# A change to a kernel

A Trainium2 kernel in raw Bass. Each change is traced through the code before it is run; then its result is given, and at the end why.

## The inputs

From the reference program:

~~~python
D_MODEL = 1024
BATCH = 1
SEQ = 1024
DEPTH = 2
DEC_BATCH = 8
DEC_SEQ = 8
PAST_LEN = 1024
PAGE_SIZE = 128
HEAD_DIM = 64
A_HEADS = 16
A_KV_HEADS = 4
A_GROUP = A_HEADS // A_KV_HEADS
A_WINDOW = 128
A_Q_W = A_HEADS * HEAD_DIM
A_KV_W = A_KV_HEADS * HEAD_DIM
A_QKV_WIDTH = A_Q_W + 2 * A_KV_W
B_SLOTS = 8
B_PATTERNS = ((128, 1), (512, 4), (2048, 16))
B_N_GROUPS = len(B_PATTERNS)
B_HEADS = B_N_GROUPS * B_SLOTS
B_MAX_WINDOW = max(w for w, _ in B_PATTERNS)
D_FF = -(-8 * D_MODEL // (3 * 256)) * 256
N_A_LAYERS = DEPTH // 2
N_B_LAYERS = DEPTH - N_A_LAYERS
BLOCK = 128
EPS = 1e-6
NEG = -1e30
kernel_name = 'yoco_swa_sink_dilated_decode_step'
_drawn_inputs = setup_inputs
def setup_inputs(seed: int = 0) -> dict:
    key = jax.random.key(seed)
    ks = jax.random.split(key, 18)
    wa = min(A_WINDOW, PAST_LEN)
    wb = min(B_MAX_WINDOW, PAST_LEN)
    def nrm(k, shape, scale=1.0):
        return scale * jax.random.normal(k, shape, jnp.float32)
    return {
        'x_prompt': nrm(ks[0], (BATCH, SEQ, D_MODEL)),
        'x_sample': nrm(ks[1], (DEC_BATCH, DEC_SEQ, D_MODEL)),
        'cache_a_k': nrm(ks[2], (N_A_LAYERS, DEC_BATCH, wa, A_KV_HEADS, HEAD_DIM)),
        'cache_a_v': nrm(ks[3], (N_A_LAYERS, DEC_BATCH, wa, A_KV_HEADS, HEAD_DIM)),
        'cache_b_k': nrm(ks[4], (DEC_BATCH, wb, B_SLOTS, HEAD_DIM)),
        'cache_b_v': nrm(ks[5], (DEC_BATCH, wb, B_SLOTS, HEAD_DIM)),
        'g_attn': 1.0 + nrm(ks[6], (DEPTH, D_MODEL), 0.05),
        'g_ffn': 1.0 + nrm(ks[7], (DEPTH, D_MODEL), 0.05),
        'w_qkv_a': nrm(ks[8], (N_A_LAYERS, D_MODEL, A_QKV_WIDTH), D_MODEL ** -0.5),
        'sinks_a': nrm(ks[9], (N_A_LAYERS, A_HEADS), 0.5),
        'w_o_a': nrm(ks[10], (N_A_LAYERS, A_Q_W, D_MODEL), A_Q_W ** -0.5),
        'g_kv': 1.0 + nrm(ks[11], (D_MODEL,), 0.05),
        'w_kv_s': nrm(ks[12], (D_MODEL, 2 * B_SLOTS * HEAD_DIM), D_MODEL ** -0.5),
        'w_q_b': nrm(ks[13], (N_B_LAYERS, D_MODEL, B_HEADS * HEAD_DIM), D_MODEL ** -0.5),
        'w_o_b': nrm(ks[14], (N_B_LAYERS, B_SLOTS * HEAD_DIM, D_MODEL), (B_SLOTS * HEAD_DIM) ** -0.5),
        'w_gate_up': nrm(ks[15], (DEPTH, D_MODEL, 2 * D_FF), D_MODEL ** -0.5),
        'w_down': nrm(ks[16], (DEPTH, D_FF, D_MODEL), D_FF ** -0.5),
        'g_final': 1.0 + nrm(ks[17], (D_MODEL,), 0.05),
    }
def setup_inputs(seed=0):
    import zlib
    import numpy as np
    out = dict(_drawn_inputs(seed))
    spreads = {}
    factors = {}
    for name, (base, spread) in spreads.items():
        noise = np.random.default_rng([zlib.crc32(name.encode()), seed]).standard_normal(out[name].shape)
        drawn = base * np.exp(spread * noise) if base else spread * noise
        out[name] = __import__('jax').numpy.asarray(drawn.astype(out[name].dtype))
    for name, factor in factors.items():
        out[name] = (out[name] * factor).astype(out[name].dtype)
    return out
~~~

## The kernel

This version passes the check below. Parts that the changes do not touch are left out, as marked.

~~~python
import numpy as np
import concourse.bass as bass
from concourse import mybir
from concourse.alu_op_type import AluOpType as ALU
F32 = mybir.dt.float32
F32R = mybir.dt.float32r
ACT = mybir.ActivationFunctionType
P = 128
DM = 1024
SEQ = 1024
NEWB, NEWT = 8, 8
NEW = NEWB * NEWT
TOK = SEQ + NEW
KT = DM // P
# ... lines 15 to 19 left out
DFF = -(-8 * DM // (3 * 256)) * 256
# ... lines 21 to 24 left out
SCALE = HD ** -0.5
UNSCALE = 1.0 / SCALE
CH = ((0, 384), (384, 384), (768, TOK - 768))
MT = -(-TOK // P)
FCH = (6, 6, 5, 5)
UROW = B_SLOTS * HD + 2 * B_SLOTS
# ... lines 31 to 37 stand in the diff
    out = [("kA", 2, KT), ("vA", 2, KT), ("qA", 8, KT), ("oA", 8, KT)]
    for l in range(2):
        if l == 1:
            out += [("kB", 4, KT), ("vB", 4, KT), ("qB", 12, KT), ("oB", 8, 4)]
        for c, n in enumerate(FCH):
            out += [(f"gu{l}{c}", 2 * n, KT), (f"dn{l}{c}", 8, n)]
    return out
class Plan:
    def __init__(self):
        self.first, self.groups, self.count, self.depth, self.order = {}, {}, {}, {}, []
        self.scaled = {}
        s = g = z = 0
        for name, n, nk in phases():
            self.first[name], self.groups[name], self.count[name], self.depth[name] = s, g, n, nk
            self.order.append(name)
            s += n
            self.scaled[name] = z
            z += n if name[:2] not in ("oA", "oB", "dn") else 0
            g += 0 if name[0] == "v" else n // 2
    def end(self, name):
        return self.first[name] + self.count[name]
    def next(self, name):
        at = self.order.index(name) + 1
# ... lines 61 to 63 left out
PLAN = Plan()
def program(nc, t):
    from contextlib import ExitStack
    ctx = ExitStack()
    with ctx:
        base = [16512]
        def at(name, shape, off, dt=F32):
            return nc.alloc_sbuf_tensor_at(name, shape, dt, offset=off)
# ... lines 72 to 76 left out
        XT = at("XT", [P, KT * TOK], take(KT * W4))
        o_xh, o_xl = take(KT * W4 + 256), take(KT * W4 + 256)
        XH = at("XH", [P, KT * TOK + 64], o_xh, F32R)
# ... lines 80 to 84 left out
        IDN = at("IDN", [P, P], take(512))
        ONES = at("ONES", [P, P], take(512))
        GAIN = at("GAIN", [P, 6 * KT], take(4 * 6 * KT))
# ... lines 88 to 90 left out
        STD = at("STD", [P, MT], take(64))
        RST = at("RST", [P, MT], take(64))
        EPSB = at("EPSB", [P, 1], take(4))
        SM = at("SM", [P, 96], take(384))
        R = base[0]
        assert R + 80000 <= 229344, R
        HH = at("HH", [P, FCH[0] * TOK], R, F32R)
        HL = at("HL", [P, FCH[0] * TOK], R + FCH[0] * W4, F32R)
        GT = at("GT", [P, TOK], R + 52224)
        HT = at("HT", [P, TOK], R + 56576)
# ... lines 101 to 107 stand in the diff
        TABA = at("TABA", [P, 16, 256], R + 50688)
        QNA = at("QNA", [P, 8, NEW], R + 67072)
        QNS = at("QNS", [P, 2, NEWB, 32], R + 69120)
        STG = at("STG", [P, 16, P], R + 71680)
        SB = at("SB", [P, 4, 2, 256], o_wh)
        PT = at("PT", [P, 2, 512], o_wl)
        OSB = at("OSB", [P, 2, 512], o_wl + 4096)
        KCA = at("KCA", [P, NEWB, 2, P], R)
        VCA = at("VCA", [P, NEWB, 256], R + 8192)
        PSA = at("PSA", [P, NEWB, 192], R + 16384)
        PTA = at("PTA", [P, NEWB, P], R + 22528)
        PTN = at("PTN", [P, NEWB, P], R + 26624)
        TSA = at("TSA", [P, P + 120], R + 30720)
        QB = at("QB", [P, 12 * SEQ], R)
        KB = at("KB", [P, 4 * SEQ], R + 49152)
        QNB = at("QNB", [P, 12, NEW], R + 65536)
        KNB = at("KNB", [P, 4, NEW], R + 68608)
        VNB = at("VNB", [P, 512], R + 69632)
        VST = at("VST", [P, MT, 512], R)
        WH2 = at("WH2", [P, 2, KT * P], R + 18432, F32R)
        WL2 = at("WL2", [P, 2, KT * P], R + 26624, F32R)
        VG = [at("VG0", [P, 8, 512], o_xh), at("VG1", [P, 8, 512], o_xh + 16384)]
        KP = [at("KP4", [P, 4 * SEQ], o_xl), at("KP16", [P, 4 * SEQ], o_xl + 16384)]
        TAB = [at("TAB1", [P, 8, 256], o_raw), at("TAB4", [P, 8, 256], R), at("TAB16", [P, 8, P], R + 8192)]
        UST = [at("UST0", [P, UROW], o_xh + 32768), at("UST1", [P, UROW], o_xl + 32768)]
        KC = at("KC", [P, 2, 4, KEPT], R + 12288)
        VC = at("VC", [P, 2, 6, 512], R + 36864)
        SQN = at("SQN", [P, NG, 4, 32], o_xl)
        TSB = at("TSB", [P, R16 + R4 + R1], o_xl + 1536)
        TSN = at("TSN", [P, NG, NEW], R + 79872)
        TSW = at("TSW", [P, NG, 120], o_xl + 6144)
        PSB = at("PSB", [P, 2, SCOLS], o_xl + 7584)
        PTS = at("PTS", [P, 7, P], o_xl + 18336)
        OM = at("OM", [P, 512], o_xl + 21920)
        OS = at("OS", [P, P], o_xl + 34400)
        PNB = at("PNB", [P, KEPT + NEW], o_xl + 23968)
# ... lines 144 to 150 stand in the diff
            kc0 kc1 vc0 vc1 tsb sb_tab sb_stage sb_zero sb_s sb_ttr sb_exp sb_p sb_tr sb_evA sb_evD sb_pv sb_os sb_otr sb_oh sb_ol
# ... lines 152 to 157 stand in the diff
            return ((PS[:, 3 * j:3 * j + 2, 0:384], 0, 768), (PS[:, 3 * j + 2:3 * j + 3, 0:CH[2][1]], 768, CH[2][1]))
        def like(ap, j_cols):
            return ap.rearrange("p (c n) -> p c n", c=2 if j_cols == 768 else 1)
        def loop(eng, lo, hi, body):
            if hi - lo == 1:
# ... lines 163 to 166 left out
        def groups_done(eng, name):
            for j in range(2):
                eng.wait_ge(S[f"free{j}"], PLAN.groups[name] + PLAN.count[name] // 2)
        def keys_of(b):
            w = t["bk_in"]
            w = w[b] if isinstance(b, int) else w[ds(b, 1)].rearrange("b f k -> (b f) k")
            return w.rearrange("(c p) k -> p c k", p=P)[:, :, 0:KEPT]
        def values_of(b):
            w = t["bv_in"]
            w = w[b] if isinstance(b, int) else w[ds(b, 1)].rearrange("b k d -> (b k) d")
# ... lines 177 to 183 left out
        def store_u(sp, body0, dst, g, lo=0, hi=4):
# ... lines 185 to 196 left out
        def store_q(n, j, r):
            q = QB[:, n * SEQ:(n + 1) * SEQ].rearrange("p (r i) -> p r i", r=r)
            for c, w in ((0, 384), (1, 384), (2, 256)):
                src = PS[:, 3 * j + c, 0:w].rearrange("p (i r) -> p r i", r=r)
                rb = RB[:, 384 * c:384 * c + w].rearrange("p (i r) -> p r i", r=r)
                nc.vector.tensor_tensor(q[:, :, 384 * c // r:(384 * c + w) // r], src, rb, ALU.mult)
            nc.vector.tensor_tensor(QNB[:, n, :], PS[:, 3 * j + 2, 256:320], RB[:, SEQ:TOK], ALU.mult).then_inc(S[f"free{j}"], 1)
# ... lines 204 to 211 left out
        def v_phase(eng, s, which, dst, is_act):
            for m in range(0 if is_act else 1, MT, 2):
                if m == MT - 1:
                    eng.wait_ge(S["slab"], s + 2)
                else:
                    eng.wait_ge(S["vps"], (MT - 1) * which + m + 1)
                if is_act:
                    nc.scalar.activation(dst(m), PS[:, v_bank(which, m), 0:256], ACT.Copy, scale=RST[:, m:m + 1]).then_inc(S["vev_act"], 1)
                else:
                    nc.vector.tensor_scalar(dst(m), PS[:, v_bank(which, m), 0:256], RST[:, m:m + 1], None, ALU.mult).then_inc(S["vev_dve"], 1)
        def raw_count(s, j):
            return (s - j) // 2 + 1 if isinstance(s, int) else (s - j + 2) // 2
        PLAN_S = [0, 4, 7, 11, 14]
        PLAN_H = [[1, 7, 13, 18], [23, 29, 35, 40]]
        @block.sync
        def _(sp):
            def slab(s, j, nk, src):
# ... lines 229 to 239 left out
            sp.dma_start(GAIN[:], t["gains"]).then_inc(S["gain"], 16)
            slabs("kA", t["w_kA"])
            for k in range(KT):
                sp.dma_start(XT[:, k * TOK:(k + 1) * TOK], t["xT"][k]).then_inc(xin[k], 16)
            sp.dma_start(IDN[:], t["ident"]).then_inc(S["const"], 16)
            slabs("vA", t["w_vA"])
            sp.wait_ge(S["sqs"], KT)
# ... lines 247 to 263 left out
            sp.wait_ge(S["wl"], PLAN.end("qB"))
            sp.dma_start(TAB[0][:], t["tabB1"]).then_inc(S["tab1"], 16)
            sp.wait_ge(S["slab"], PLAN.end("qB"))
# ... lines 267 to 300 left out
            def merge_load(b, j):
                src = t["u"][:, ds(b * P, P), :].rearrange("g p d -> p g d")
# ... lines 303 to 311 left out
                    sp.dma_start(VC[:, j], values_of(b)).then_inc(S[f"vc{j}"], 16)
                    sp.wait_ge(S["m_om"], b - 1)
                    merge_load(b, j)
            loop(sp, 1, 4, sample_loads)
            slabs("oB", t["w_oB"])
            for c in range(len(FCH)):
# ... lines 318 to 332 stand in the diff
            sp.wait_ge(S["rows_out"], 16 * 5)
        @block.gpsimd
        def _(pool):
            nc.gpsimd.memset(EPSB[:], EPS).then_inc(S["eps"], 1)
            nc.gpsimd.memset(SQS[:, TOK:], 0.0).then_inc(S["pad"], 1)
            nc.gpsimd.memset(ONES[:], 1.0).then_inc(S["ones"], 1)
            pool.wait_ge(S["gain"], 16)
            def scale(name, gain, lo=0, hi=None):
                s0, n = PLAN.first[name], PLAN.count[name]
                def pair(i):
                    for j in range(2):
# ... lines 344 to 346 left out
                        g = GAIN[:, gain * KT:(gain + 1) * KT].unsqueeze(2).to_broadcast([P, KT, P])
                        nc.gpsimd.tensor_tensor(w, w, g, ALU.mult).then_inc(S["scaled"], 1)
                loop(pool, lo, n // 2 if hi is None else hi, pair)
            scale("kA", 0)
            scale("vA", 0)
            scale("qA", 0, 0, 1)
# ... lines 353 to 371 left out
            pool.dma_start(t["avN"][P:P + NEW], VA[0:NEW, 8, :]).then_inc(S["rows_out"], 16)
# ... lines 373 to 389 left out
            pool.dma_start(t["bv"][SEQ:TOK], VST[0:NEW, 8, :]).then_inc(S["vst_out"], 16)
# ... lines 391 to 397 left out
            def reorder(p, x):
                r = PATTERNS[1 + x][1]
                nc.gpsimd.tensor_copy(KP[x][:, ds(p * SEQ, SEQ)].rearrange("p (r i) -> p r i", r=r),
                                      KB[:, ds(p * SEQ, SEQ)].rearrange("p (i r) -> p r i", r=r)).then_inc(S["kperm"], 1)
# ... lines 402 to 411 left out
            pool.wait_ge(S["slab"], PLAN.end("qB"))
# ... lines 413 to 428 left out
            def merge(b, j, staged):
                pool.wait_ge(S["sb_stage"], 2 * staged)
                pool.wait_ge(S["m_c"], b + 1)
                c = SM[:, 64:88].unsqueeze(2).to_broadcast([P, 24, HD])
                for g in range(NG):
                    u = MG[j][:, g, 0:512].rearrange("p (h d) -> p h d", h=8)
                    nc.gpsimd.tensor_tensor(u, u, c[:, 8 * g:8 * g + 8, :], ALU.mult).then_inc(S["m_add"], 1)
                pool.wait_ge(S["m_add"], 4 * b + 3)
                nc.gpsimd.tensor_tensor(MG[j][:, 0, 0:512], MG[j][:, 0, 0:512], MG[j][:, 1, 0:512], ALU.add).then_inc(S["m_add"], 1)
# ... lines 438 to 440 left out
                nc.gpsimd.tensor_tensor(OM[:], MG[j][:, 0, 0:512], MG[j][:, 2, 0:512], ALU.add).then_inc(S["m_om"], 1)
# ... lines 442 to 449 left out
                sample(2 * i + 2, False, 2 * i + 1)
                merge(2 * i + 1, 1, 2 * i + 3)
            loop(pool, 1, 3, pair)
            sample(7, False, 6)
            merge(6, 0, 8)
# ... lines 455 to 463 stand in the diff
            def split_hi(name, x, j, to=WH, after=2):
                s, nk = PLAN.first[name] + x, PLAN.depth[name]
                if not (isinstance(s, int) and s < 2):
                    act.wait_ge(S["slab"], s + 1 - after)
                if name[:2] in ("oA", "oB", "dn"):
                    act.wait_ge(S[f"raw{j}"], 16 * raw_count(s, j))
                else:
                    act.wait_ge(S["scaled"], PLAN.scaled[name] + x + 1)
                nc.scalar.copy(to[:, j, 0:nk * P], RAW[:, j, 0:nk * P]).then_inc(S["wh"], 1)
            def t_phase(name, evac, prefetch=True):
                s0, n = PLAN.first[name], PLAN.count[name]
                def pair(i, last=False):
                    for j in range(2):
                        if not last:
                            split_hi(name, 2 * i + j + 2, j)
                        elif prefetch and PLAN.next(name):
                            split_hi(PLAN.next(name), j, j)
                        if evac:
                            evac(i, j, s0 + 2 * i + j)
                loop(act, 0, n // 2 - 1, pair)
                pair(n // 2 - 1, True)
# ... lines 485 to 487 left out
            def squares(norm, k, j):
                q = KT * norm + k
                if not (isinstance(k, int) and q < 2):
                    act.wait_ge(S["sqs"], q - 1)
                nc.scalar.activation(SQ[:, j, :], XT[:, ds(k * TOK, TOK)], ACT.Square).then_inc(S["sq"], 1)
            def high(k):
                nc.scalar.copy(XH[:, ds(k * TOK, TOK)], XT[:, ds(k * TOK, TOK)]).then_inc(S["xh"], 1)
            def after_o(norm, name):
                act.wait_ge(S["slab"], PLAN.end(name))
                for k in range(KT - 1):
                    high(k)
                act.wait_ge(S["free1"], PLAN.groups[name] + KT // 2)
                high(KT - 1)
                squares(norm, KT - 1, 1)
            def roots(norm, columns=False):
                for c, (a, w) in enumerate(CH):
                    act.wait_ge(S["sums"], PLAN_S[norm] + c + 1)
                    nc.scalar.activation(RB[:, a:a + w], PS[:, 6 + c % 2, 0:w], ACT.Sqrt, bias=EPSB[:],
                                         scale=1.0 / DM).then_inc(S["std"], 1)
                if columns:
                    act.wait_ge(S["sums"], PLAN_S[norm] + 4)
                    nc.scalar.activation(STD[:], PS[:, 7, 0:MT], ACT.Sqrt, bias=EPSB[:], scale=1.0 / DM).then_inc(S["std"], 1)
# ... lines 510 to 514 left out
            act.wait_ge(S["eps"], 1)
            roots(0, True)
            t_phase("kA", None)
            act.wait_ge(S["rb"], 4)
# ... lines 519 to 521 left out
            def attention(units0, n_bodies, peel, widths, finish):
                def exp_unit(i, u, w):
                    U = units0 + 8 * i + u
                    act.wait_ge(S["ttr"], U + 1)
                    for kk in range(2):
                        h = 2 * u + kk
                        ins = nc.scalar.activation(SB[:, u % 4, kk, 0:w], SB[:, u % 4, kk, 0:w], ACT.Exp,
                                                   bias=SM[:, h:h + 1], scale=-1.0, accum_out=SM[:, 16 + h:17 + h])
                    ins.then_inc(S["exp"], 1)
                def evac(i, u, w):
# ... lines 532 to 535 left out
                    nc.scalar.copy(PT[:, 1, 0:2 * w], PS[:, 3, 0:2 * w]).then_inc(S["pev1"], 1)
# ... lines 537 to 552 left out
            def finish_a(i, prev, st, cur):
# ... lines 554 to 556 left out
                def hi(b, h):
                    act.wait_ge(S["otr"], 2 * b + h + 1)
                    dst = XH[:, 0:KT * TOK].rearrange("p (k n) -> p k n", k=KT)[:, 4 * h:4 * h + 4, ds(b * P, P)]
                    nc.scalar.copy(dst, PS[:, 6 + h, :].rearrange("p (k n) -> p k n", k=4)).then_inc(S["ohi"], 1)
# ... lines 561 to 568 left out
            act.wait_ge(S["slab"], PLAN.end("qA"))
            attention(0, 8, 1, lambda u, first: P if first else 256, finish_a)
            act.wait_ge(S["tsa"], 32)
            for b in range(NEWB):
                act.wait_ge(S["sa_ttr"], 2 * b + 2)
                nc.scalar.activation(PSA[:, b, :], PSA[:, b, :], ACT.Exp, bias=SM[:, b:b + 1], scale=-1.0,
                                     accum_out=SM[:, 16 + b:17 + b]).then_inc(S["sa_exp"], 1)
            nc.scalar.activation(SM[:, 32:40], SM[:, 0:8], ACT.Exp, bias=SINKS[:, 0:1]).then_inc(S["sa_es"], 1)
            for q in range(2):
                act.wait_ge(S["sa_tr"], q + 1)
                nc.scalar.copy(PTA[:, 4 * q:4 * q + 4, :], PS[:, 2 + q, :].rearrange("p (b n) -> p b n", b=4)).then_inc(S["sa_evA"], 1)
            for a in range(2):
                act.wait_ge(S["sa_pv"], a + 1)
                for kk in range(2):
# ... lines 583 to 588 stand in the diff
                    if not split and isinstance(k, int) and k == KT - 1:
                        return
                    act.wait_ge(S[f"free{j}"], PLAN.groups[name] + i + 1)
# ... lines 592 to 597 stand in the diff
            t_phase("oA", evac_sq(1, "oA"))
            after_o(1, "oA")
            roots(1)
            act.wait_ge(S["rows_out"], 48)
            def ffn(l):
                for c, nf in enumerate(FCH):
                    h0, fill0 = PLAN_H[l][c], PLAN.groups[f"gu{l}{c}"]
                    def evac_gu(i, j, s, h0=h0, fill0=fill0):
                        if j == 0:
                            act.wait_ge(S["free0"], fill0 + i + 1)
                            nc.scalar.activation(GT[:], GT[:], ACT.Silu).then_inc(S["silu"], 1)
                        else:
                            act.wait_ge(S["free1"], fill0 + i + 1)
                            nc.scalar.copy(HH[:, ds(i * TOK, TOK)], HT[:]).then_inc(S["hh"], 1)
# ... lines 612 to 620 stand in the diff
            roots(2, True)
            t_phase("kB", None)
            act.wait_ge(S["rb"], PLAN_S[2] + 4)
            for j in range(2):
                split_hi("vB", 2 + j, j, WH2, 4)
# ... lines 626 to 629 left out
            t_phase("qB", None, prefetch=False)
            act.wait_ge(S["slab"], PLAN.end("qB"))
            for g in range(NG):
                attention(64 + 32 * g, 4, int(g == 0), widths_b(g), None)
            def sample(b, j):
                act.wait_ge(S["sb_ttr"], 4 * b + 4)
                nc.scalar.activation(PSB[:, j, :], PSB[:, j, :], ACT.Exp, bias=SM[:, 3:4], scale=-1.0,
# ... lines 637 to 640 left out
            def sample_keys(b):
# ... lines 642 to 644 left out
                nc.scalar.copy(PTS[:, 0:4, :], PS[:, 5, :].rearrange("p (c n) -> p c n", c=4)).then_inc(S["sb_evA"], 1)
            def sample_out(b):
# ... lines 647 to 649 left out
                nc.scalar.copy(OS[:], PS[:, 7, 0:P]).then_inc(S["sb_os"], 1)
                act.wait_ge(S["sb_otr"], b + 1)
                for kk in range(2):
                    src = PS[64 * kk:64 * kk + 64, 2, 0:P].rearrange("p (a n) -> p a n", a=4)[:, :, 8 * kk:8 * kk + 8]
                    dst = XH[64 * kk:64 * kk + 64, 0:4 * TOK].rearrange("p (k n) -> p k n", k=4)[:, :, ds(SEQ + b * NEWT, NEWT)]
                    nc.scalar.copy(dst, src).then_inc(S["sb_oh"], 1)
            def merge_out(b):
                act.wait_ge(S["m_tr"], b + 1)
                dst = XH[:, 0:4 * TOK].rearrange("p (k n) -> p k n", k=4)[:, :, ds(b * P, P)]
                nc.scalar.copy(dst, PS[:, 0, :].rearrange("p (k n) -> p k n", k=4)).then_inc(S["m_hi"], 1)
# ... lines 660 to 675 left out
            batch(8, 0)
            merge_out(7)
            act.wait_ge(S["rows_out"], 80)
            start("oB")
            t_phase("oB", evac_sq(3, "oB"))
# ... lines 681 to 692 stand in the diff
                dve.wait_ge(S["wh"], s + 1)
                nc.vector.tensor_tensor(lo[:, j, 0:nk * P], RAW[:, j, 0:nk * P], hi[:, j, 0:nk * P].bitcast(F32),
                                        ALU.subtract).then_inc(S["wl"], 1)
            def t_phase(name, evac, prefetch=True, peel=False):
                s0, n, nk = PLAN.first[name], PLAN.count[name], PLAN.depth[name]
                def pair(i, last=False):
                    for j in range(2):
                        s = s0 + 2 * i + j
                        if not last:
                            split_lo(s + 2, j, nk)
                        elif prefetch and PLAN.next_depth(name):
                            split_lo(s + 2, j, PLAN.next_depth(name))
                        if evac:
                            evac(i, j, s)
                if peel:
                    pair(0)
                loop(dve, int(peel), n // 2 - 1, pair)
                pair(n // 2 - 1, True)
# ... lines 711 to 713 left out
            def low(x, k, j=None):
                dve.wait_ge(S["xh"], KT * x + k + 1)
                nc.vector.tensor_tensor(XL[:, ds(k * TOK, TOK)], XT[:, ds(k * TOK, TOK)],
                                        XH[:, ds(k * TOK, TOK)].bitcast(F32), ALU.subtract).then_inc(S["xn"], 1)
            def add_squares(norm, k, j):
                dve.wait_ge(S["sq"], KT * norm + k + 1)
                if isinstance(k, int) and k == 0:
                    if norm:
                        dve.wait_ge(S["sums"], PLAN_S[norm])
                    nc.vector.tensor_copy(SQS[:, 0:TOK], SQ[:, 0, :]).then_inc(S["sqs"], 1)
                else:
                    dve.wait_ge(S["sqs"], KT * norm + k)
                    nc.vector.tensor_tensor(SQS[:, 0:TOK], SQS[:, 0:TOK], SQ[:, j, :], ALU.add).then_inc(S["sqs"], 1)
            def rstd(norm, columns=False):
                for c, (a, w) in enumerate(CH):
                    dve.wait_ge(S["std"], PLAN_S[norm] + c + 1)
                    nc.vector.reciprocal(RB[:, a:a + w], RB[:, a:a + w]).then_inc(S["rb"], 1)
                if columns:
                    dve.wait_ge(S["std"], PLAN_S[norm] + 4)
                    nc.vector.reciprocal(RST[:], STD[:]).then_inc(S["rb"], 1)
                dve.wait_ge(S["rb"], PLAN_S[norm] + 3 + columns)
# ... lines 735 to 745 left out
            def evac_kA(i, j, s):
                dve.wait_ge(S["slab"], s + 1)
# ... lines 748 to 753 left out
            def evac_rows(dst, new):
                def evac(i, j, s):
                    dve.wait_ge(S["slab"], s + 1)
# ... lines 757 to 759 left out
                    times_rms(new[:, ds(n, 1), :].rearrange("p a n -> p (a n)"), j, SEQ, NEW).then_inc(S[f"free{j}"], 1)
                return evac
            t_phase("qA", evac_rows(QA, QNA), prefetch=False)
            def attention(units0, n_bodies, peel, widths, table, loaded, init, stats, stats_read, norm, extra):
                first_of_all = lambda i: i == 0 and units0 in (0, 64)
                def scores(i, u, w):
# ... lines 766 to 773 left out
                    for kk in range(2):
                        h = 2 * u + kk
                        ins = nc.vector.tensor_tensor_reduce(
                            out=SB[:, u % 4, kk, 0:w], in0=PS[:, u % 2, kk * w:(kk + 1) * w], in1=table(u, kk, w),
                            scale=-SCALE, scalar=init(h), op0=ALU.add, op1=ALU.min, accum_out=SM[:, h:h + 1])
# ... lines 779 to 809 left out
            def stats_a(b, h):
                dve.wait_ge(S["esink"], 2 * b + h + 1)
                lo = 8 * h
                nc.vector.tensor_tensor(SM[:, 64 + lo:72 + lo], SM[:, 16 + lo:24 + lo], SM[:, 48 + lo:56 + lo], ALU.add).then_inc(S["rl"], 1)
                dve.wait_ge(S["rl"], 4 * b + 2 * h + 1)
                nc.vector.reciprocal(SM[:, 80 + lo:88 + lo], SM[:, 64 + lo:72 + lo]).then_inc(S["rl"], 1)
            def norm_a(b, h):
# ... lines 817 to 821 left out
                nc.vector.tensor_tensor(OSB[:, h, :].rearrange("p (a d) -> p a d", a=8),
                                        PS[:, 4 + h, :].rearrange("p (a d) -> p a d", a=8),
                                        SM[:, 80 + lo:88 + lo].unsqueeze(2).to_broadcast([P, 8, HD]),
                                        ALU.mult).then_inc(S[f"onorm{h}"], 1)
            def extra_a(i, prev, st, cur):
# ... lines 827 to 831 left out
                def lo_part(b, h):
                    dve.wait_ge(S["ohi"], 2 * b + h + 1)
                    xl = XL[:, 0:KT * TOK].rearrange("p (k n) -> p k n", k=KT)[:, 4 * h:4 * h + 4, ds(b * P, P)]
                    xh = XH[:, 0:KT * TOK].rearrange("p (k n) -> p k n", k=KT)[:, 4 * h:4 * h + 4, ds(b * P, P)]
                    nc.vector.tensor_tensor(xl, PS[:, 6 + h, :].rearrange("p (k n) -> p k n", k=4),
                                            xh.bitcast(F32), ALU.subtract).then_inc(S["olo"], 1)
# ... lines 838 to 846 left out
            nc.vector.tensor_scalar(NSINK[:], SINK[:], -1.0, None, ALU.mult).then_inc(S["nsink"], 1)
            dve.wait_ge(S["nsink"], 1)
            dve.wait_ge(S["slab"], PLAN.end("qA"))
# ... lines 850 to 853 left out
            nc.vector.tensor_scalar(SINKS[:, 1:2], SINKS[:, 0:1], -1.0, None, ALU.mult).then_inc(S["nsink"], 1)
# ... lines 855 to 859 left out
            for b in range(NEWB):
# ... lines 861 to 866 left out
                nc.vector.tensor_tensor_reduce(out=PSA[:, b, P:192], in0=PS[:, b % 2, P:192], in1=TSA[:, w0:w0 + 64],
                                               scale=-SCALE, scalar=SM[:, 8 + b:9 + b], op0=ALU.add, op1=ALU.min,
                                               accum_out=SM[:, b:b + 1]).then_inc(S["sa_ttr"], 1)
            dve.wait_ge(S["sa_es"], 1)
            nc.vector.tensor_tensor(SM[:, 40:48], SM[:, 16:24], SM[:, 32:40], ALU.add).then_inc(S["sa_p"], 1)
            dve.wait_ge(S["sa_p"], 1)
            nc.vector.reciprocal(SM[:, 48:56], SM[:, 40:48]).then_inc(S["sa_p"], 1)
            dve.wait_ge(S["sa_p"], 2)
            nc.vector.tensor_tensor(PSA[:], PSA[:], SM[:, 48:56].unsqueeze(2).to_broadcast([P, NEWB, 192]),
                                    ALU.mult).then_inc(S["sa_p"], 1)
# ... lines 877 to 879 left out
            for a in range(2):
                for kk in range(2):
                    dve.wait_ge(S["sa_out"], 2 * a + kk + 1)
                    src = PS[64 * kk:64 * kk + 64, 6 + a, :].rearrange("p (b k g i) -> p k g b i", b=8, k=2, g=4)[:, kk]
                    xh, xl = (X[64 * kk:64 * kk + 64, 0:KT * TOK].rearrange("p (k n) -> p k n", k=KT)[:, 4 * a:4 * a + 4, SEQ:TOK]
                              .rearrange("p g (b i) -> p g b i", b=8) for X in (XH, XL))
                    nc.vector.tensor_tensor(xl, src, xh.bitcast(F32), ALU.subtract).then_inc(S["sa_outlo"], 1)
            def add_residual(n, j, s):
                dve.wait_ge(S["slab"], s + 1)
# ... lines 889 to 892 left out
            def evac_res(norm=None, split=False, late=False):
                def evac(i, j, s):
                    n = 2 * i + j
                    if late and isinstance(n, int) and n == KT - 1:
                        return
                    add_residual(n, j, s)
                    if norm is not None and not (isinstance(n, int) and n == 0):
                        add_squares(norm, n - 1, 1 - j)
                        if split:
                            low(norm, n - 1)
                return evac
            def after_o(norm, name):
                dve.wait_ge(S["slab"], PLAN.end(name))
# ... lines 906 to 914 left out
            t_phase("oA", evac_res(1, late=True), peel=True)
            after_o(1, "oA")
            rstd(1)
            dve.wait_ge(S["rows_out"], 48)
            def ffn(l):
                for c, nf in enumerate(FCH):
                    h0, fill0 = PLAN_H[l][c], PLAN.groups[f"gu{l}{c}"]
                    def evac_gu(i, j, s, h0=h0, fill0=fill0):
                        dve.wait_ge(S["slab"], s + 1)
                        if j == 0:
                            dve.wait_ge(S["free1"], fill0 + i)
                            times_rms(GT[:, 0:768], 0, 0, 768)
                            times_rms(GT[:, 768:TOK], 0, 768, 320).then_inc(S["free0"], 1)
                            dve.wait_ge(S["silu"], h0 + i)
                            nc.vector.tensor_tensor(GT[:], GT[:], RB[:], ALU.mult).then_inc(S["gt"], 1)
                            return
                        dve.wait_ge(S["gt"], h0 + i)
                        dve.wait_ge(S["hx"], h0 + i)
                        for n, (ps, off, w) in enumerate(bank_parts(1)):
                            ins = nc.vector.tensor_tensor(like(HT[:, off:off + w], w), like(GT[:, off:off + w], w), ps, ALU.mult)
                        ins.then_inc(S["free1"], 1)
                        dve.wait_ge(S["hh"], h0 + i)
                        nc.vector.tensor_tensor(HL[:, ds(i * TOK, TOK)], HT[:], HH[:, ds(i * TOK, TOK)].bitcast(F32),
# ... lines 938 to 946 stand in the diff
            dve.sem_inc(S["hx"], 1)
            ffn(0)
            rstd(2, True)
            t_phase("kB", evac_rows(KB, KNB))
            for j in range(2):
# ... lines 952 to 960 left out
            for n in range(PLAN.count["qB"]):
                if n < PLAN.count["qB"] - 2:
                    split_lo(s0 + n + 2, n % 2, KT)
                dve.wait_ge(S["slab"], s0 + n + 1)
# ... lines 965 to 979 left out
            dve.wait_ge(S["slab"], PLAN.end("qB"))
# ... lines 981 to 988 left out
            def sample(b, j):
                nc.vector.tensor_copy(TSN[:], TSW[:, :, ds(56 - 8 * b, NEW)]).then_inc(S["sb_tab"], 1)
# ... lines 991 to 995 left out
                for bank, c0, w, tab, off in segs:
                    nc.vector.tensor_tensor_reduce(out=PSB[:, j, off:off + w], in0=PS[:, bank, c0:c0 + w], in1=tab,
                                                   scale=-SCALE, scalar=1e38 if n == 0 else SM[:, n - 1:n], op0=ALU.add,
# ... lines 999 to 1002 left out
                nc.vector.tensor_tensor_reduce(out=PSB[:, j, 1152:SCOLS].rearrange("p (g n) -> p g n", g=NG),
                                               in0=PS[:, 1, P:P + NG * NEW].rearrange("p (g n) -> p g n", g=NG),
                                               in1=TSN[:], scale=-SCALE, scalar=SM[:, 2:3],
                                               op0=ALU.add, op1=ALU.min, accum_out=SM[:, 3:4]).then_inc(S["sb_ttr"], 1)
            def weights(b, j):
# ... lines 1008 to 1017 left out
                nc.vector.tensor_tensor(SM[:, 16:40].rearrange("p (g h) -> p g h", g=NG),
                                        SM[:, 40:64].rearrange("p (g h) -> p g h", g=NG), m[:, :, 520:528],
                                        ALU.mult).then_inc(S["m_sum"], 1)
                dve.wait_ge(S["m_sum"], 3 * b + 1)
                nc.vector.tensor_reduce(SM[:, 88:96], SM[:, 16:40].rearrange("p (g h) -> p h g", g=NG),
                                        mybir.AxisListType.X, ALU.add).then_inc(S["m_sum"], 1)
                dve.wait_ge(S["m_sum"], 3 * b + 2)
                nc.vector.reciprocal(SM[:, 16:24], SM[:, 88:96]).then_inc(S["m_sum"], 1)
# ... lines 1026 to 1028 left out
                nc.vector.tensor_tensor(SM[:, 64:88].rearrange("p (g h) -> p g h", g=NG),
                                        SM[:, 40:64].rearrange("p (g h) -> p g h", g=NG),
                                        SM[:, 16:24].unsqueeze(1).to_broadcast([P, NG, 8]), ALU.mult).then_inc(S["m_c"], 1)
            def sums(b, j):
                q = PSB[:, j, :]
                dve.wait_ge(S["sb_exp"], b + 1)
                if not (isinstance(b, int) and b == 0):
                    dve.wait_ge(S["sb_tr"], 2 * b)
                nc.vector.reciprocal(SM[:, 9:10], SM[:, 8:9]).then_inc(S["sb_p"], 1)
                nc.vector.tensor_tensor(q[:, 512:768], q[:, 512:768], q[:, 256:512], ALU.add).then_inc(S["sb_p"], 1)
                nc.vector.tensor_tensor(q[:, 1152:1216], q[:, 1152:1216], q[:, 1216:1280], ALU.add).then_inc(S["sb_p"], 1)
                dve.wait_ge(S["sb_p"], 6 * b + 3)
                r1 = q[:, 512:1024].rearrange("p (c n) -> p c n", c=2)[:, :, 192:256]
                nc.vector.tensor_tensor(r1, r1, q[:, 1024:1152].rearrange("p (c n) -> p c n", c=2), ALU.add).then_inc(S["sb_p"], 1)
                nc.vector.tensor_tensor(q[:, 1152:1216], q[:, 1152:1216], q[:, 1280:1344], ALU.add).then_inc(S["sb_p"], 1)
                dve.wait_ge(S["sb_p"], 6 * b + 5)
                rl = SM[:, 9:10]
                nc.vector.tensor_scalar(PNB[:, 0:256], q[:, 0:256], rl, None, ALU.mult)
                nc.vector.tensor_scalar(PNB[:, 256:768], q[:, 512:1024], rl, None, ALU.mult)
                nc.vector.tensor_scalar(PNB[:, 768:832], q[:, 1152:1216], rl, None, ALU.mult).then_inc(S["sb_p"], 1)
# ... lines 1049 to 1066 left out
            def batch(b, j):
                if not (isinstance(b, int) and b == 0):
                    sample_keys(b - 1)
                if not (isinstance(b, int) and b == NEWB):
                    sample(b, j)
                    weights(b, j)
                    sums(b, j)
# ... lines 1074 to 1083 left out
            batch(8, 0)
            merge_out(7)
            start("oB")
            dve.wait_ge(S["rows_out"], 80)
            t_phase("oB", evac_res(3, late=True), peel=True)
# ... lines 1089 to 1098 stand in the diff
            def tiles(x, first=0):
                return lambda k, a, n: x[:, (k + first) * TOK + a:(k + first) * TOK + a + n]
            def slab(s, j, nk, hi, lo, fill, operand):
                pe.wait_ge(S["wl"], s + 1)
                if not (isinstance(fill, int) and fill == 0):
                    pe.wait_ge(S[f"free{j}"], fill)
                for k in range(nk):
                    if operand:
                        operand(k)
                    for n, (w, x) in enumerate(((WH, hi), (WH, lo), (WL, hi))):
                        for c, (a, width) in enumerate(CH):
                            ins = mm(PS[:, 3 * j + c, 0:width], w[:, j, k * P:(k + 1) * P], x(k, a, width),
                                     start=(k == 0 and n == 0), stop=(k == nk - 1 and n == 2))
                ins.then_inc(S["slab"], 1)
            def t_phase(name, hi, lo, operand, norm=None, columns=False):
                s0, n, nk, g0 = PLAN.first[name], PLAN.count[name], PLAN.depth[name], PLAN.groups[name]
                def pair(i):
                    for j in range(2):
                        slab(s0 + 2 * i + j, j, nk, hi, lo, g0 + i, operand)
                        if norm is not None and isinstance(i, int) and i + j == 0:
                            sums(norm, columns)
                if norm is not None:
                    pair(0)
                loop(pe, 0 if norm is None else 1, n // 2, pair)
            def sums(norm, columns=False):
                pe.wait_ge(S["sqs"], KT * (norm + 1))
                for c, (a, w) in enumerate(CH):
                    if c == 2:
                        pe.wait_ge(S["std"], PLAN_S[norm] + 1)
                    mm(PS[:, 6 + c % 2, 0:w], ONES[:], SQS[:, a:a + w], start=True, stop=True).then_inc(S["sums"], 1)
                if columns:
                    pe.wait_ge(S["std"], PLAN_S[norm] + 2)
                    for m in range(MT):
                        ins = mm(PS[:, 7, m:m + 1], SQS[:, m * P:(m + 1) * P], ONES[:, 0:1], start=True, stop=True)
                    ins.then_inc(S["sums"], 1)
            def v_phase(s, which, norm, hi=WH, lo=WL, after=None):
                pe.wait_ge(S["wl"], s + 2)
                for m in range(MT):
                    n = m + MT * (which == 2)
                    if n == 0:
                        pe.wait_ge(S["std"], PLAN_S[norm] + 4)
# ... lines 1140 to 1149 left out
                    if m == MT - 1:
                        ins.then_inc(S["slab"], 2)
# ... lines 1152 to 1156 left out
            def xn_ready(x):
                return lambda k: pe.wait_ge(S["xn"], KT * x + k + 1)
# ... lines 1159 to 1272 left out
            def ffn(l):
                for c, nf in enumerate(FCH):
# ... lines 1275 to 1277 left out
                    t_phase(f"dn{l}{c}", tiles(HH), tiles(HL), lambda k: pe.wait_ge(S["hx"], h0 + k + 1))
# ... lines 1279 to 1336 left out
            def sample_values(b, j, first=False):
# ... lines 1338 to 1346 left out
                nc.tensor.transpose(PS[0:NEW, 6, 256:384], PNB[:, KEPT:KEPT + NEW], IDN[:]).then_inc(S["sb_tr"], 1)
# ... lines 1348 to 1366 left out
                nc.tensor.transpose(PS[:, 2, 0:P], OS[:], IDN[:]).then_inc(S["sb_otr"], 1)
# ... lines 1368 to 1379 left out
            loop(pe, 1, 3, pair)
            sample_scores(7, 1)
            sample_values(6, 0)
            sample_values(7, 1)
            merged(7)
            pe.wait_ge(S["sb_ol"], 16)
# ... lines 1386 to 1392 stand in the diff
    d = -(np.float32(slope) * dist.astype(np.float32)) * np.float32(UNSCALE)
    return np.where(valid, d, np.float32(NEG)).astype(np.float32)
def key_order():
    k = np.arange(PAST)
    low, near = k % 16 < 8, k >= PAST // 2
    return np.concatenate([k[low & ~near], k[low & near], k[~low & near], k[~low & ~near]])
def a_head(u, kk):
    return A_GRP * (2 * (u // A_GRP) + kk) + u % A_GRP
def host_tables():
# ... lines 1402 to 1418 left out
    dn = i[:, None] - w
# ... lines 1420 to 1439 left out
def kernel(**inputs):
# ... lines 1441 to 1462 left out
    for l in range(2):
        gu, dn = x["w_gate_up"][l], x["w_down"][l]
# ... lines 1465 to 1502 left out
~~~

## The check

Each version is built for the chip and then run in the instruction-level simulator with its race detector on. The run must end, and the outputs must be finite and agree with the reference within bounds. A version can fail by a data race, a semaphore race, a deadlock, NaN or inf, wrong values, a read of memory that it has not written, or a refusal by the build. The simulator fills memory that was never written with NaN and refuses most reads of bytes that still belong to an earlier tile.

## Change 1, to the kernel above

~~~diff
--- before.py
+++ after.py
@@ -31,7 +31,7 @@
 KEPT = 768
 LAG = 3
 PV_LAG = LAG + 2
-YPOOL = 2
+BY_DVE, BY_POOL = (0, 1, 2, 3, 4, 7), (5, 6)
 R16, R4, R1 = 512, 512, 128
 SCOLS = R16 + R4 + R1 + NG * NEW
 def phases():
@@ -101,7 +101,7 @@
         SQ = at("SQ", [P, 2, TOK], R + 60928)
         RB = at("RB", [P, TOK], R + 71680)
         SQS = at("SQS", [P, MT * P], R + 76032)
-        YT = at("YT", [P, KT, TOK], R)
+        YT = at("YT", [P, KT, TOK], o_xh)
         QA = at("QA", [P, 8 * SEQ], R)
         KA = at("KA", [P, 2 * TOK], R + 32768)
         VA = at("VA", [P, MT, 256], R + 41472)
@@ -144,7 +144,7 @@
         MG = [at("MG0", [P, NG, UROW], o_xl + 27296), at("MG1", [P, NG, UROW], R)]
         PS = ctx.enter_context(nc.psum_tensor("PS", [P, 8, 512], F32))
         names = """raw0 raw1 wh wl slab free0 free1 vps vev_act vev_dve const ones gain pad
-            sq sqs sums std rb eps xh xn silu gt yg yp yt yout scaled hh hx
+            sq sqs sums std rb eps xh xn silu gt yg yp yt yout tres tsq tcol tstd trst trow trb scaled hh hx
             stage clear score ttr exp tr pev0 pev1 pv dsink esink rl stat onorm0 onorm1 otr ohi olo
             tabA nsink tab1 tab4 tab16 kperm vnew vst_out vg0 vg1 ust0 ust1
             cA tsa sa_q sa_s sa_ttr sa_exp sa_es sa_p sa_tr sa_evA sa_evD sa_pv sa_out sa_outlo
@@ -152,6 +152,7 @@
             turn mg0 mg1 m_min m_d m_w m_sum m_c m_add m_om m_tr m_hi m_lo rows_out copies""".split()
         S = {n: ctx.enter_context(nc.semaphore("s_" + n)) for n in names}
         xin = [ctx.enter_context(nc.semaphore(f"s_xin{k}")) for k in range(KT)]
+        rows = PS[:].rearrange("p b n -> p (b n)")
         block = ctx.enter_context(nc.Block())
         ds = bass.ds
         def bank_parts(j):
@@ -318,15 +319,11 @@
                 copies(sp, 4 + c)
                 slabs(f"gu1{c}", t[f"w_gu1{c}"])
                 slabs(f"dn1{c}", t[f"w_dn1{c}"])
-            for k in range(KT):
-                if k < 2 * YPOOL:
-                    k = k // 2 if k % 2 == 0 else KT - YPOOL + k // 2
+            for k in (0, 1, 5, 2, 3, 6, 4, 7):
+                if k in BY_DVE:
+                    sp.wait_ge(S["yt"], BY_DVE.index(k) + 1)
                 else:
-                    k -= YPOOL
-                if k < KT - YPOOL:
-                    sp.wait_ge(S["yt"], k + 1)
-                else:
-                    sp.wait_ge(S["yp"], k - (KT - YPOOL) + 1)
+                    sp.wait_ge(S["yp"], BY_POOL.index(k) + 1)
                 sp.dma_start(t["yT"][k], YT[:, k, :]).then_inc(S["yout"], 16)
             sp.wait_ge(S["yout"], 16 * KT)
             sp.wait_ge(S["copies"], 16 * 18)
@@ -455,9 +452,9 @@
             merge(7, 1, 8)
             for c in range(len(FCH)):
                 scale(f"gu1{c}", 4)
-            pool.wait_ge(S["rb"], PLAN_S[4] + 3)
-            for n, k in enumerate(range(KT - YPOOL, KT)):
-                pool.wait_ge(S["yg"], n + 1)
+            pool.wait_ge(S["trb"], 2)
+            for k in BY_POOL:
+                pool.wait_ge(S["yg"], k + 1)
                 nc.gpsimd.tensor_tensor(YT[:, k, :], YT[:, k, :], RB[:], ALU.mult).then_inc(S["yp"], 1)
         @block.scalar
         def _(act):
@@ -583,6 +580,10 @@
                     src = PS[64 * kk:64 * kk + 64, 6 + a, :].rearrange("p (b k g i) -> p k g b i", b=8, k=2, g=4)[:, kk]
                     dst = XH[64 * kk:64 * kk + 64, 0:KT * TOK].rearrange("p (k n) -> p k n", k=KT)[:, 4 * a:4 * a + 4, SEQ:TOK]
                     nc.scalar.copy(dst.rearrange("p g (b i) -> p g b i", b=8), src).then_inc(S["sa_out"], 1)
+            def by_gain(k):
+                g = GAIN[:, ds(5 * KT + k, 1)]
+                nc.scalar.activation(YT[:, ds(k, 1), :].rearrange("p a n -> p (a n)"), XT[:, ds(k * TOK, TOK)], ACT.Copy,
+                                     scale=g).then_inc(S["yg"], 1)
             def evac_sq(norm, name, split=False):
                 def evac(i, j, s):
                     k = 2 * i + j
@@ -592,6 +593,8 @@
                     squares(norm, k, j)
                     if split:
                         high(k)
+                    if norm == 4:
+                        by_gain(k)
                 return evac
             act.wait_ge(S["pv"], 64)
             start("oA")
@@ -612,9 +615,6 @@
                     t_phase(f"gu{l}{c}", evac_gu)
                     if c == len(FCH) - 1:
                         t_phase(f"dn{l}{c}", evac_sq(2 + 2 * l, f"dn{l}{c}", split=l == 0))
-                        if l == 1:
-                            act.wait_ge(S["free1"], PLAN.groups[f"dn{l}{c}"] + KT // 2)
-                            squares(4, KT - 1, 1)
                     else:
                         t_phase(f"dn{l}{c}", None)
             ffn(0)
@@ -681,12 +681,17 @@
             after_o(3, "oB")
             roots(3)
             ffn(1)
-            act.wait_ge(S["slab"], PLAN.end("dn13"))
-            for k in range(KT - YPOOL, KT):
-                g = GAIN[:, 5 * KT + k:5 * KT + k + 1]
-                nc.scalar.activation(YT[:, k, :], XT[:, k * TOK:(k + 1) * TOK], ACT.Copy, scale=g).then_inc(S["yg"], 1)
-                if k == KT - YPOOL:
-                    roots(4)
+            nc.scalar.activation(STD[:, 0:1], EPSB[:], ACT.Sqrt)
+            for c, (a, w) in enumerate(CH):
+                act.wait_ge(S["tres"], c + 1)
+                nc.scalar.activation(SQ[:, 1, a:a + w], XT[:, (KT - 1) * TOK + a:(KT - 1) * TOK + a + w],
+                                     ACT.Square).then_inc(S["tsq"], 1)
+            act.wait_ge(S["tcol"], 1)
+            nc.scalar.activation(STD[0:NEW, MT - 1:MT], PS[0:NEW, 6, MT - 1:MT], ACT.Sqrt, bias=EPSB[0:NEW], scale=1.0 / DM)
+            nc.scalar.activation(STD[:, 0:MT - 1], PS[:, 6, 0:MT - 1], ACT.Sqrt, bias=EPSB[:], scale=1.0 / DM).then_inc(S["tstd"], 1)
+            by_gain(KT - 1)
+            act.wait_ge(S["trow"], 1)
+            nc.scalar.copy(RB[:, 0:512], rows[:, 0:512]).then_inc(S["trb"], 1)
         @block.vector
         def _(dve):
             def split_lo(s, j, nk, hi=WH, lo=WL):
@@ -938,9 +943,9 @@
                                                 ALU.subtract).then_inc(S["hx"], 1)
                     t_phase(f"gu{l}{c}", evac_gu)
                     if c == len(FCH) - 1:
-                        t_phase(f"dn{l}{c}", evac_res(2 + 2 * l, split=l == 0), peel=True)
-                        add_squares(2 + 2 * l, KT - 1, 1)
+                        t_phase(f"dn{l}{c}", evac_res(2 + 2 * l, split=l == 0, late=l == 1), peel=True)
                         if l == 0:
+                            add_squares(2, KT - 1, 1)
                             low(2, KT - 1)
                     else:
                         t_phase(f"dn{l}{c}", evac_res())
@@ -1089,10 +1094,20 @@
             after_o(3, "oB")
             rstd(3)
             ffn(1)
-            rstd(4)
-            for k in range(KT - YPOOL):
-                nc.vector.scalar_tensor_tensor(YT[:, k, :], XT[:, k * TOK:(k + 1) * TOK],
-                                               GAIN[:, 5 * KT + k:5 * KT + k + 1], RB[:], ALU.mult, ALU.mult).then_inc(S["yt"], 1)
+            add_squares(4, KT - 2, 0)
+            dve.wait_ge(S["slab"], PLAN.end("dn13"))
+            for c, (a, w) in enumerate(CH):
+                x = XT[:, (KT - 1) * TOK + a:(KT - 1) * TOK + a + w]
+                nc.vector.tensor_tensor(x, x, PS[:, 3 + c, 0:w], ALU.add).then_inc(S["tres"], 1)
+            dve.wait_ge(S["tstd"], 1)
+            nc.vector.reciprocal(RST[0:NEW, MT - 1:MT], STD[0:NEW, MT - 1:MT])
+            nc.vector.reciprocal(RST[:, 0:MT - 1], STD[:, 0:MT - 1]).then_inc(S["trst"], 1)
+            dve.wait_ge(S["trow"], 1)
+            nc.vector.tensor_copy(RB[:, 512:TOK], rows[:, 512:TOK]).then_inc(S["trb"], 1)
+            dve.wait_ge(S["trb"], 2)
+            for k in BY_DVE:
+                dve.wait_ge(S["yg"], k + 1)
+                nc.vector.tensor_tensor(YT[:, k, :], YT[:, k, :], RB[:], ALU.mult).then_inc(S["yt"], 1)
         @block.tensor
         def _(pe):
             mm = nc.tensor.matmul
@@ -1386,7 +1401,21 @@
             pe.wait_ge(S["m_lo"], 8)
             t_phase("oB", tiles(XH), tiles(XH, 4), None)
             ffn(1)
-            sums(4)
+            pe.wait_ge(S["sqs"], 5 * KT - 1)
+            for m in range(MT):
+                if m % 3 == 0:
+                    pe.wait_ge(S["tsq"], m // 3 + 1)
+                n = min(P, TOK - m * P)
+                mm(PS[0:n, 6, m:m + 1], SQS[:, m * P:m * P + n], ONES[:, 0:1], start=True, stop=False)
+                ins = mm(PS[0:n, 6, m:m + 1], SQ[:, 1, m * P:m * P + n], ONES[:, 0:1], start=False, stop=True)
+            ins.then_inc(S["tcol"], 1)
+            pe.wait_ge(S["trst"], 1)
+            groups_done(pe, "dn12")
+            pe.wait_ge(S["free0"], PLAN.groups["dn13"] + KT // 2)
+            for m in range(MT):
+                n = min(P, TOK - m * P)
+                ins = nc.tensor.transpose(rows[:, m * P:m * P + n], RST[0:n, m:m + 1].to_broadcast([n, P]), IDN[0:n, 0:n])
+            ins.then_inc(S["trow"], 1)
 def slopes(n):
     return np.asarray(2.0 ** (-8.0 * (np.arange(n) + 1) / n), dtype=np.float32)
 def penalty(slope, dist, valid):
~~~

### Trace

1. Hunks in order. `YPOOL` becomes `BY_DVE`/`BY_POOL`. `YT` moves from R to `o_xh`. Semaphores tres, tsq, tcol, tstd, trst, trow and trb are added, with `rows`, a flat view of PSUM. SP stores `yT` in the order 0,1,5,2,3,6,4,7. Pool waits on trb and on yg k+1. ACT gains `by_gain`, called in `evac_sq` for norm 4; its old tail squares go, and a new tail writes SQ half 1, STD and RB[0:512]. DVE uses `late` for l == 1, with a new tail on XT tile 7, RST, RB[512:] and YT. PE replaces `sums(4)` with column sums in bank 6 and transposes into banks 0 to 2.

2. YT space. KT*TOK*4 = 8*4352 = 34816 bytes, and XH was given 34816 + 256, so YT stays below `o_xl`. `SQ`, `GT`, `HT`, `HH` and `RB` lie in R, which YT no longer touches.

3. Can `by_gain(0)` overwrite XH while PE still reads it? The XH readers are the gu13 slabs; dn13 reads `tiles(HH), tiles(HL)`. ACT first waits `free{j}` >= groups[dn13]+i+1. DVE raises that only after `dve.wait_ge(S["slab"], s + 1)` for a dn13 slab, and PE matmuls complete in program order. Every gu13 read is over, so the overwrite is ordered.

4. yg counts. On ACT, the loop runs i = 0..2 (k = 0..5), then `pair(3, True)` gives k = 6; k = 7 is an int and returns early. So yg reaches 7 in k order, and the tail's `by_gain(KT - 1)` makes 8. Consumers wait for k+1: Pool 6 and 7, DVE 1..5 and 8. The k = 7 call stands before ACT's trow wait, so no cycle forms there. Its gain column is 47 of 48. GAIN was loaded before Pool's `scaled` increments, on which ACT has long depended.

5. `by_gain` in the dynamic loop gives `scale=` a register-offset [P,1] operand. The printed passing lines show static scale columns only. The Trainium skill does not say that such an operand is refused, so this stays a small build doubt, not a finding.

6. DVE residual and squares. With `late`, n = 7 returns before both `add_residual(7)` and `add_squares(4, 6, 0)`. The tail issues `add_squares(4, KT - 2, 0)`: it waits sq >= 39, which is the k = 6 square, and sqs >= 38, then raises sqs to 39. PE waits `5 * KT - 1` = 39, so the count agrees. For l == 0, `late` is false and `add_squares(2, KT - 1, 1)` is kept.

7. Tail residual: DVE waits slab end(dn13), then adds PS banks 3, 4, 5 at widths 384, 384, 320 into XT tile 7. These are the j = 1 banks of the last slab. The last free1 increment no longer happens; who waits for it? The old ACT wait is deleted, and PE waits free1 only up to groups[dn12]+4 through `groups_done`, and groups[dn13]+3 for its last slab. Both are reached without it.

8. SQ half 1. ACT overwrites it after tres c+1. Its earlier reader is `add_squares` for k = 5. Is that read finished? DVE waited sqs >= 38 before the k = 6 add, which is its completion, and tres comes later on DVE. The read is closed.

9. Column sums. For m = 0..2 PE needs tsq 1 (columns 0..383), m = 3..5 needs 2 (to 767), m = 6..8 needs 3 (to 1087); n is 64 at m = 8. Each m opens with start=True on SQS and adds SQ with start=False. The next start clears bits over bank 6 but not data, and the previous pair is already complete, so no partial sum is lost. The earlier bank 6 readers are in roots(3); DVE's rstd(3) waited for their std, and PE's sqs wait carries that order. The total covers squares 0..6 plus 7.

10. STD. The warm-up activation writes STD[:, 0:1] from EPSB, written under eps. Is the second write of column 0 ordered after it? Later ACT increments tsq feed PE, PE raises tcol, and ACT waits tcol; ACT is strict FIFO. The old STD reader is DVE's rstd(2), far behind. Column 8 is read and written on partitions 0..63 only, which are exactly what m = 8 wrote; columns 0..7 have all 128. The last of the two Sqrt ops raises tstd, then DVE takes both reciprocals and raises trst on the second. RST's unused half of column 8 is never read by PE.

11. Transposes. `RST[0:n, m:m+1].to_broadcast([n, P])` gives in_ [n,128], identity [n,n], output [128,n]; in.T @ identity puts RST[q,m] at column q of every partition. That is the broadcast row wanted. m = 0..3 lies in bank 0, 4..7 in bank 1, 8 in bank 2; no output crosses a bank. Are banks 0..2 still read by DVE? The last reader is the k = 6 residual, and PE waits free0 >= groups[dn13]+4, which that residual raises. This is closed too.

12. RB. ACT copies bank 0 and DVE copies 512:1088 from banks 1 and 2. They use different banks, so they do not collide; the Trainium skill's page on advanced engine details says one instruction may read several banks. Earlier RB readers (gu13 evacuation on DVE) precede trst. trb gets one increment from each engine, and both waiters ask for 2, so no wait can be met by the wrong one. DVE's wait on trb also covers its own RB read after write.

13. Cycle check: slab → tres → tsq → tcol → tstd → trst → trow → trb → yt/yp → yout. Each link is issued before its engine waits on a later one. SP: yt indices 0,1,2,3,4,7 → 1..6 and yp 5,6 → 1,2, in the producers' own order. sums, std and rb stop at norm 3's totals, and Pool's `PLAN_S[4] + 3` wait is gone.

14. Values: sqrt(sum/1024 + eps), reciprocal, times XT*gain. This is the same formula, with a harmless change of rounding order. Seven more semaphores leave the printed list under the 256 on the core, of which some are reserved.

15. Weighing. No certain fault was found. The riskiest access is `by_gain` writing YT over XH during dn13; ACT's `free{j}` wait, fed by DVE's slab wait, closes it. The next is the transposes over banks 0..2, closed by the free0 wait. What remains is the build doubt of step 5 and the zero-step transpose operand. The forecast is a pass.

Verdict before the run: it passes the check (chance of passing: 80 in 100).

### Result

The version passed the check. It also gave the right result on a Trainium2 chip.

## Why change 1 passed

A near version failed with a data race:

~~~text
PsumBankConflict: PSUM bank conflict (core 0): DVE READ(PS) and the earlier Activation READ(PS) both use PSUM bank 0, partitions 0-31, and nothing orders them: the earlier instruction is Activation instruction #906 and engine DVE is only synchronized with Activation instructions through #904.
Prior Instruction I-3815 : ACT TensorCopy wait:S[s_trow]>=1 out=[dt.float32@RB_70_set:[[1088, 128], [1, 1088]]] in=[dt.float32@PS_set:[[4096, 128], [1, 1088]]]  update:S[s_trb]++1
[cut]
~~~

From that version to this one:

~~~diff
--- before.py
+++ after.py
@@ -453,5 +453,5 @@
             for c in range(len(FCH)):
                 scale(f"gu1{c}", 4)
-            pool.wait_ge(S["trb"], 1)
+            pool.wait_ge(S["trb"], 2)
             for k in BY_POOL:
                 pool.wait_ge(S["yg"], k + 1)
@@ -692,5 +692,5 @@
             by_gain(KT - 1)
             act.wait_ge(S["trow"], 1)
-            nc.scalar.copy(RB[:], rows[:, 0:TOK]).then_inc(S["trb"], 1)
+            nc.scalar.copy(RB[:, 0:512], rows[:, 0:512]).then_inc(S["trb"], 1)
         @block.vector
         def _(dve):
@@ -1104,7 +1104,9 @@
             nc.vector.reciprocal(RST[:, 0:MT - 1], STD[:, 0:MT - 1]).then_inc(S["trst"], 1)
             dve.wait_ge(S["trow"], 1)
+            nc.vector.tensor_copy(RB[:, 512:TOK], rows[:, 512:TOK]).then_inc(S["trb"], 1)
+            dve.wait_ge(S["trb"], 2)
             for k in BY_DVE:
                 dve.wait_ge(S["yg"], k + 1)
-                nc.vector.tensor_tensor(YT[:, k, :], YT[:, k, :], rows[:, 0:TOK], ALU.mult).then_inc(S["yt"], 1)
+                nc.vector.tensor_tensor(YT[:, k, :], YT[:, k, :], RB[:], ALU.mult).then_inc(S["yt"], 1)
         @block.tensor
         def _(pe):
~~~

The easiest place to break is the broadcast row that the transposes leave in PSUM banks 0 to 2, because ACT and DVE both start on it after `trow` reaches 1. ACT runs `nc.scalar.copy(RB[:, 0:512], rows[:, 0:512])`, which is 512 fp32 words, exactly bank 0. DVE runs `nc.vector.tensor_copy(RB[:, 512:TOK], rows[:, 512:TOK])`, which lies in banks 1 and 2. Nothing orders the two reads, and nothing has to.

In the near version ACT copied `rows[:, 0:TOK]`, and DVE used `rows[:, 0:TOK]` as an operand of its multiplies. The message names that clash: a DVE read and an Activation read of bank 0, with DVE synchronized only through #904 while the ACT copy is #906. The prior instruction printed waits on `s_trow` and reads 1088 columns.

The PSUM skill page gives the rule: two engines on one bank and quadrant at once collide, reads against reads included. Now DVE's multiplies take `RB[:]` from SBUF. `RB` has two producers, so `dve.wait_ge(S["trb"], 2)` and Pool's `pool.wait_ge(S["trb"], 2)` require both increments. The old Pool wait of 1 sufficed when ACT alone wrote `RB`. The chip run also gave the right result.

The trace in hindsight. The forecast was right. Step 12 decided it: it separated bank 0 from banks 1 and 2 and counted both `trb` increments. Recounts agree: `5 * KT - 1` is 39, `YT` needs 34816 bytes, seven semaphores were added, and `yg` ends at 8. Step 15 ranked `by_gain` over XH as riskiest and did not name the bank split, though the near version broke there. The result settles the doubt of step 5 about the register-offset `scale=` operand and the doubt about the broadcast transpose operand in step 15: both built and gave right values. Steps 7 and 9 lean on the residual, `rstd(3)` and `groups_done` bodies, printed only in part or elsewhere in the kernel, without a conflict.

To carry over. When two engines are released by one semaphore to read the same PSUM result on the same partitions, check that their column ranges fall in different banks (512 fp32 words each) or that a wait orders the two reads, since two unordered reads collide too; then check that every consumer that reads what both wrote into a buffer is ordered after both writes, here by waiting for both increments.
